# A change to a kernel

A Trainium2 kernel in raw Bass. Each change is traced through the code before it is run; then its result is given, and at the end why.

## The inputs

From the reference program:

~~~python
D_MODEL = 1024
BATCH = 1
SEQ = 512
DEPTH = 1
D_SC = 512
SC_KERNEL = 3
D_POOL = 512
POOL_WINDOWS = (2, 4, 8, 16)
N_POOL_GROUPS = 4
POOL_GROUP = D_POOL // N_POOL_GROUPS
POOL_OUT_GROUP = D_MODEL // N_POOL_GROUPS
D_CONF = 512
CONF_KERNEL = 31
N_DIFF_HEADS = 4
DIFF_HEAD_DIM = 64
D_DIFF_QK = N_DIFF_HEADS * 2 * DIFF_HEAD_DIM
D_DIFF_V = N_DIFF_HEADS * 2 * DIFF_HEAD_DIM
Q_BLOCK = 128
N_BRANCHES = 4
N_IN = 3 * D_SC + D_POOL + 2 * D_CONF + 2 * D_DIFF_QK + D_DIFF_V + N_BRANCHES * D_MODEL
D_FF = 2816
FFN_KERNEL = 3
EPS = 1e-6
_first_inputs = first_inputs
_narrow_inputs = first_inputs
GDN_HEADS = 8
GDN_HEAD_DIM = 64
GDN_WIDTH = GDN_HEADS * GDN_HEAD_DIM
GDN_CONV = 4
GDN_CHUNK = 64
RWKV_HEADS = 8
RWKV_HEAD_DIM = 64
RWKV_WIDTH = RWKV_HEADS * RWKV_HEAD_DIM
DECAY_LORA = 64
ICLR_LORA = 64
GATE_LORA = 160
RWKV_COLS = 3 * RWKV_WIDTH + DECAY_LORA + ICLR_LORA + GATE_LORA
D_IN = 3 * GDN_WIDTH + GDN_WIDTH + 2 * GDN_HEADS + RWKV_COLS + 2 * D_MODEL
def setup_inputs(seed=0):
    out = dict(first_inputs(seed))
    for name, value in second_inputs(seed + 1).items():
        if name != "x":
            out[name + "_2"] = value
    for name, value in third_inputs(seed + 2).items():
        if name != "x":
            out[name + "_3"] = value
    return out
def setup_inputs(seed=0):
    import zlib
    import numpy as np
    out = dict(_drawn_inputs(seed))
    spreads = {}
    factors = {'gla_norm_w_3': 7.984,
     'a_log_f_3': 15.733,
     'd_skip_3': 64.0,
     'conv_b_3': 3.526,
     'dt_bias_f_3': 6.243,
     'dt_bias_b_3': 5.582,
     'a_log_b_3': 6.359,
     'ssm_norm_w_3': 3.505,
     'norm2_w_3': 4.302}
    for name, (base, spread) in spreads.items():
        noise = np.random.default_rng([zlib.crc32(name.encode()), seed]).standard_normal(out[name].shape)
        drawn = base * np.exp(spread * noise) if base else spread * noise
        out[name] = __import__('jax').numpy.asarray(drawn.astype(out[name].dtype))
    for name, factor in factors.items():
        out[name] = (out[name] * factor).astype(out[name].dtype)
    return out
~~~

## The kernel

This version passes the check below. Parts that the changes do not touch are left out, as marked.

~~~python
import math
from contextlib import ExitStack
import numpy as np
import concourse.bass as bass
from concourse import mybir
F32 = mybir.dt.float32
F32R = mybir.dt.float32r
I32 = mybir.dt.int32
ALU = mybir.AluOpType
ACT = mybir.ActivationFunctionType
AX_X = mybir.AxisListType.X
P = 128
T = 512
# ... lines 14 to 19 left out
CTX = 256
# ... lines 21 to 101 left out
def stage_rstd(nc, core, src, dst, per, ones, count, eps, toks=T):
# ... lines 103 to 108 left out
        acc = s.ps("acc", [P, 4, 512])
# ... lines 110 to 145 left out
        acc = s.ps("acc", [P, banks, 512])
# ... lines 147 to 209 left out
def keep_warm(nc, core, bank, times):
    for _ in range(times):
        nc.tensor.matmul(bank, core.ones[:], core.pick[:].rearrange("p q c -> p (q c)"), start=True,
                         stop=True)
# ... lines 214 to 233 left out
class Feed:
    def __init__(self, nc, core, s, first, last, raw=3, cut=4):
        self.nc, self.core, self.deep, self.cut = nc, core, raw, cut
        self.base = core.pieces.index(first)
# ... lines 238 to 288 left out
    def __init__(self, nc, core, s, owner, gain, acc, parts=None, mod=None, squares=None, bufs=None):
        self.nc, self.core, self.gain, self.acc, self.parts, self.mod = nc, core, gain, acc, parts, mod
# ... lines 291 to 310 left out
    def scalar(self, act):
        act.wait_ge(self.inverted, 1)
        self.nc.scalar.activation(self.rstd[:], self.rstd[:], ACT.Sqrt).then_inc(self.rooted, 1)
        if self.parts is None:
            return
        for k in range(DT):
            act.wait_ge(self.scaled, k + 1)
            if self.mod is None:
                ins = self.nc.scalar.activation(self.parts[0][:, k], self.buf[:, k % 3], ACT.Copy)
            else:
                ins = self.nc.scalar.activation(self.parts[0][:, k], self.buf[:, k % 3], ACT.Identity,
                                                bias=self.mod[1][:, k:k + 1])
            ins.then_inc(self.cut, 1)
# ... lines 324 to 336 left out
        v, core = self.nc.vector, self.core
# ... lines 338 to 372 left out
        self.nc, self.core, self.acc, self.chunks = nc, core, acc, chunks
# ... lines 374 to 433 left out
def stage_ffn(nc, core, feed, h, tag, gain, mod=None, conv=None, conv_up=False, scale=None, squares=False,
# ... lines 435 to 439 left out
    with ExitStack() as ctx:
# ... lines 441 to 444 left out
        acc, low = s.ps("acc", [P, 4, 512]), s.ps("low", [P, 2, 512])
# ... lines 446 to 456 left out
        with nc.Block() as block:
# ... lines 458 to 470 left out
            def _(pe):
                steps = 0
                norm.tensor(pe)
                keep_warm(nc, core, ada_acc[:], 6)
# ... lines 475 to 621 left out
def stage_norm(nc, core, src, gain, mod=None, toks=T, dst=None, parts=None, start=()):
# ... lines 623 to 665 left out
    def __init__(self, nc, core, s, feed, x, acc, jobs, half=None, width=64, ready=None, slots=None):
        self.nc, self.core, self.feed, self.x, self.acc, self.jobs = nc, core, feed, x, acc, jobs
# ... lines 668 to 709 left out
    def scalar(self, act, upto):
        a = self.nc.scalar
        for t in self.turns("act", upto):
            name, j, kind, to, by = self.jobs[t]
            cols = self.core.piece_shapes[self.core.pieces.index((name, j))][1]
            src = self.acc[:cols, t % 2, :self.toks]
            out = to if kind in self.KEPT else self.out[:cols, self.slot[t], :self.toks]
            self.feed.done(act, name, j)
            if kind not in self.KEPT and self.turn[t]:
                act.wait_ge(self.stored[self.slot[t]], 16 * self.turn[t])
            if kind == "keep":
                a.activation(to, src, ACT.Copy, scale=by).then_inc(self.act_free, 1)
            if kind == "copy":
                a.activation(out, src, ACT.Copy).then_inc(self.act_free, 1)
            if kind == "tanh":
                a.activation(out, src, ACT.Tanh, scale=0.5).then_inc(self.act_free, 1)
            if kind == "silu":
                n = self.count(t, self.SHAPED)
                if n > 2:
                    act.wait_ge(self.shaped, n - 2)
                a.activation(out, src, ACT.Copy, scale=0.5).then_inc(self.tapped, 1)
                a.activation(self.bend[:, n % 2], src, ACT.Tanh, scale=0.5).then_inc(self.act_free, 1)
            if kind == "conv":
                a.activation(out, src, ACT.Identity, scale=self.half[:, 4 * by + 2:4 * by + 3],
                             bias=self.half[:, 96 + by:97 + by]).then_inc(self.tapped, 1)
            if kind == "mix":
                a.activation(out, src, ACT.Copy, scale=by[0][:cols]).then_inc(self.tapped, 1)
            if kind == "taps":
                a.activation(out, src, ACT.Copy, scale=self.half[:, 4 * by + 3:4 * by + 4]).then_inc(self.tapped, 1)
            if t:
                self.bend_tile(act, t - 1)
            self.feed.ahead(act, name, j)
        if self.at["act"] == len(self.jobs) and upto > len(self.jobs):
            self.bend_tile(act, len(self.jobs) - 1)
# ... lines 744 to 804 left out
    def sync(self, sp, upto):
        for t in self.turns("sp", upto):
            name, j, _, _, _ = self.jobs[t]
            self.feed.load(sp, self.feed.index(name, j) + self.feed.cut + self.feed.deep - 1)
            if t >= 2:
                self.store(sp, t - 2)
        if self.at["sp"] == len(self.jobs) and upto > len(self.jobs):
            for t in range(max(len(self.jobs) - 2, 0), len(self.jobs)):
                self.store(sp, t)
    def store(self, sp, t):
        name, j, kind, to, _ = self.jobs[t]
        if kind in self.KEPT:
            return
        cols = to.shape[0]
        if kind in self.SHAPED:
            sp.wait_ge(self.shaped, self.count(t, self.SHAPED))
        else:
            sp.wait_ge(self.act_free, self.count(t, ("keep", "copy", "tanh", "silu")))
        sp.dma_start(to, self.out[:cols, self.slot[t], :self.toks]).then_inc(self.stored[self.slot[t]], 16)
    def all_stored(self, sp):
        for n in range(self.slots):
            many = sum(job[2] not in self.KEPT and slot == n for job, slot in zip(self.jobs, self.slot))
            if many:
                sp.wait_ge(self.stored[n], 16 * many)
def stage_branch(nc, core, feed, name, y, merged, gates, first=False):
    n_in = y.shape[1]
    per = max(n_in // DT, 1)
    with ExitStack() as ctx:
        s = core.scope(nc, ctx, "branch")
        y_hi, y_lo = split_tiles(s, "y", [P, n_in, T])
        gin, part = s.sb("gin", [P, 4, T]), s.sb("part", [P, 2, T])
        acc = s.ps("acc", [P, 4, 512])
        cut, lesser, freed, gated = (s.sem(n) for n in ("cut", "lesser", "freed", "gated"))
        gate_in = [s.sem(f"gate_in{n}") for n in range(4)]
        end = feed.index(name, DT * per - 1) + 1
        with nc.Block() as block:
            @block.sync
            def _(sp):
                for m in range(DT):
                    feed.load(sp, feed.index(name, m * per) + feed.deep)
                    if m >= 4:
                        sp.wait_ge(freed, m - 3)
                    sp.dma_start(gin[:, m % 4], gates[m * P:(m + 1) * P]).then_inc(gate_in[m % 4], 16)
                feed.load(sp, end + feed.cut - 1 + feed.deep)
            @block.gpsimd
            def _(pool):
                feed.split_lo(pool, end + feed.cut - 1)
            @block.scalar
            def _(act):
                for k in range(n_in):
                    nc.scalar.activation(y_hi[:, k], y[:, k], ACT.Copy).then_inc(cut, 1)
                    if k % 3 == 0:
                        feed.split_hi(act, min(feed.index(name, 0) + k // 3 + 1, feed.index(name, 0) + feed.cut))
                for m in range(DT * per - 1):
# ... lines 859 to 864 stand in the diff
                    for k in range(n_in):
                        if k % DT == 0:
                            w_hi, w_lo = feed.take(pe, name, m * per + k // DT)
                        if m == 0:
                            pe.wait_ge(lesser, k + 1)
                        last = product(nc, acc[:, m % 4], (w_hi[:, k % DT], w_lo[:, k % DT]), (y_hi[:, k], y_lo[:, k]),
                                       k == 0, k == n_in - 1)
                        if k % DT == min(n_in, DT) - 1:
                            feed.spent(last)
            @block.vector
            def _(dve):
                v = nc.vector
                for k in range(n_in):
                    dve.wait_ge(cut, k + 1)
                    v.tensor_tensor(y_lo[:, k], y[:, k], y_hi[:, k].bitcast(F32), ALU.subtract).then_inc(lesser, 1)
                for m in range(DT):
                    feed.done(dve, name, m * per + per - 1)
                    dve.wait_ge(gate_in[m % 4], 16 * (m // 4 + 1))
                    if not first and m >= 2:
                        dve.wait_ge(gated, m - 1)
                    to = merged[:, m] if first else part[:, m % 2]
                    v.scalar_tensor_tensor(out=to, in0=gin[:, m % 4], scalar=1.0, in1=acc[:, m % 4], op0=ALU.add,
                                           op1=ALU.mult).then_inc(freed, 1)
                    if not first:
                        dve.wait_ge(freed, m + 1)
                        v.tensor_tensor(merged[:, m], merged[:, m], part[:, m % 2], ALU.add).then_inc(gated, 1)
def stage_merge(nc, core, feed, name, h, merged, gain):
    with ExitStack() as ctx:
        s = core.scope(nc, ctx, "merge")
        acc, by = s.ps("acc", [P, 4, 512]), s.sb("by", [P, DT])
        cut, lesser, added, squared, sq_added, ready = (
            s.sem(n) for n in ("cut", "lesser", "added", "squared", "sq_added", "ready"))
        end = feed.index(name, DT - 1) + 1
        with nc.Block() as block:
            @block.sync
            def _(sp):
                feed.load(sp, end + feed.cut - 1 + feed.deep)
            @block.gpsimd
            def _(pool):
                feed.split_lo(pool, end + feed.cut - 1)
            @block.scalar
            def _(act):
                for k in range(DT):
                    nc.scalar.activation(h[0][:, k], merged[:, k], ACT.Copy).then_inc(cut, 1)
                    if k % 2 == 0:
                        feed.split_hi(act, feed.index(name, 0) + k // 2 + 1)
                for m in range(DT):
                    if m < DT - 1:
                        feed.ahead(act, name, m)
# ... lines 914 to 950 left out
def stage_first_mixer(nc, core, feed, h, outer, x_loaded):
# ... lines 952 to 955 left out
    acc, score = outer.ps("acc", [P, 2, 512]), outer.ps("score", [P, 4, 512])
# ... lines 957 to 990 left out
    with nc.Block() as block:
        @block.sync
        def _(sp):
# ... lines 994 to 997 left out
            for i in range(4 * DT):
# ... lines 999 to 1005 left out
                sp.dma_start(gin[:, slot], core.dram["gates"][i * P:(i + 1) * P]).then_inc(gate_in[slot], 16)
                feed.load(sp, feed.index(*piece_of(i // DT, i % DT)) + feed.cut + feed.deep)
            feed.load(sp, end + feed.cut - 1 + feed.deep)
        @block.gpsimd
        def _(pool):
            nc.gpsimd.memset(pad[:, :, :taps - 1], 0.0).then_inc(made, 1)
            nc.gpsimd.memset(mask[:], 0.0).then_inc(made, 1)
            pool.wait_ge(made, 2)
            nc.gpsimd.affine_select(out=mask[:], in_=mask[:], pattern=[[-1, P]], compare_op=ALU.is_ge,
                                    fill=-1e30, base=0, channel_multiplier=1).then_inc(made, 1)
            feed.split_lo(pool, end + feed.cut - 1)
        @block.tensor
        def _(pe):
            def dense(d):
                name, j = ROWS1[d]
                w_hi, w_lo = feed.take(pe, name, j)
                if d >= 2:
                    pe.wait_ge({"A": act_free, "D": dve_free}[TAKER1[d - 2]], TAKER1[:d - 1].count(TAKER1[d - 2]))
                for c in range(DT):
                    last = product(nc, acc[:, d % 2], (w_hi[:, c], w_lo[:, c]), (h[0][:, c], h[1][:, c]), c == 0,
                                   c == DT - 1)
                feed.spent(last)
            def qk_sums(j):
                pe.wait_ge(sq, j + 1)
                if j >= 2:
                    pe.wait_ge(meaned, j - 1)
                nc.tensor.matmul(score[:, j % 2], core.halves[:], core.sq[:, j % 2], start=True, stop=True
                                 ).then_inc(sums, 1)
            def scores(n):
                hd, b = UNITS1[n]
                if n >= 2:
                    pe.wait_ge(exped, 2 * (n - 1))
                for m in range(2):
                    at = slice(64 * m, 64 * m + 64)
                    nc.tensor.matmul(score[:, 2 * (n % 2) + m, :(b + 1) * P], qk[at, hd, b * P:(b + 1) * P],
                                     qk[at, 4 + hd, :(b + 1) * P], start=True, stop=True).then_inc(scored, 1)
            def turn(n):
                _, b = UNITS1[n]
                pe.wait_ge(mixed, n + 1)
                pe.wait_ge(turned_copied, n) if n else pe.wait_ge(v_free, 4)
                for c in range(b + 1):
                    last = nc.tensor.transpose(turn_[:, c], attn[:, n % 2, c * P:(c + 1) * P], core.ident[:])
                last.then_inc(turned, 1)
            def out(n):
                hd, b = UNITS1[n]
                pe.wait_ge(turned_copied, n + 1)
                if n:
                    pe.wait_ge(out_copied, n)
                for c in range(b + 1):
# ... lines 1055 to 1062 stand in the diff
                    dense(j)
                if j:
                    qk_sums(j - 1)
            qk_sums(7)
            banks = [score[:, 2], score[:, 3], turn_[:].rearrange("p c t -> p (c t)"), out_[:]]
            for i in range(4):
                w_hi, w_lo = feed.take(pe, "v", i)
                for k in range(2):
                    for t in range(4):
                        at = slice(t * P, (t + 1) * P)
                        last = product(nc, banks[t], (h[0][:, 2 * i + k, at], h[1][:, 2 * i + k, at]),
                                       (w_hi[:, k], w_lo[:, k]), i + k == 0, 2 * i + k == DT - 1)
                feed.spent(last)
            for d in range(8, 16):
                dense(d)
                if d == 9:
                    pe.wait_ge(lam_in, 1)
                    pe.wait_ge(meaned, 8)
                    nc.tensor.matmul(score[:, 0, 0:2], core.ones[0:64, :], lam[0:64, 0:2], start=True, stop=True
                                     ).then_inc(lam_sum, 1)
            pe.wait_ge(normed, 8)
            pe.wait_ge(lam_exp, 1)
            scores(0)
            pe.wait_ge(v_free, 4)
            scores(1)
            for n in range(16):
                dense(16 + 2 * n)
                turn(n)
                if n + 2 < 16:
                    scores(n + 2)
                dense(17 + 2 * n)
                out(n)
            for d in range(48, 64):
                dense(d)
                if d in (50, 53):
                    for hd in (0, 1) if d == 50 else (2, 3):
                        pe.wait_ge(d_sq, hd + 1)
                        nc.tensor.matmul(score[:, hd], core.ones[:], core.sq[:, hd % 2], start=True, stop=True
                                         ).then_inc(d_sums, 1)
                if d == 55:
                    pe.wait_ge(tapped, 4 * taps)
                    for j in range(4):
                        last = nc.tensor.matmul(out_[:], core.ones[:], conf[:, j], start=j == 0, stop=j == 3)
                    last.then_inc(c_sums, 1)
                if d == 59:
                    for j in range(4):
                        pe.wait_ge(c_sq, j + 1)
                        last = nc.tensor.matmul(turn_[:].rearrange("p c t -> p (c t)"), core.ones[:],
                                                attn[:, j % 2] if j < 2 else core.sq[:, j % 2], start=j == 0,
# ... lines 1112 to 1142 left out
        def _(act):
            a = nc.scalar
            def evict(d):
                name, j = ROWS1[d]
                if TAKER1[d] == "A":
# ... lines 1148 to 1158 left out
                    if name == "g1":
# ... lines 1160 to 1163 left out
                        act.dma_start(core.dram["gates"][j * P:(j + 1) * P], gate[:, j % 2]).then_inc(stored[j % 2], 16)
# ... lines 1165 to 1465 left out
def first_block(nc, core):
    with ExitStack() as ctx:
        s = core.scope(nc, ctx, "first")
# ... lines 1469 to 1492 left out
        many = r.shape[-1] if len(r.shape) == 2 else r.shape[1] * r.shape[2]
# ... lines 1494 to 1498 left out
def stage_delta_rows(nc, core, feed, h, ps, a, mod, keep):
# ... lines 1500 to 1502 left out
    with ExitStack() as ctx:
# ... lines 1504 to 1509 left out
        rows_ = Rows(nc, core, s, feed, h, ps[:, 0:2], jobs, taps_, ready=norm.lesser)
# ... lines 1511 to 1517 left out
        with nc.Block() as block:
# ... lines 1519 to 1553 left out
            def _(pe):
# ... lines 1555 to 1571 left out
                keep_warm(nc, core, ps[:, 1], 7)
# ... lines 1573 to 1663 left out
        rows_ = Rows(nc, core, s, feed, h, ps[:, 0:2], jobs)
# ... lines 1665 to 1669 left out
        after = [7 + 6 * (n + 1) // NC64 for n in range(NC64)]
# ... lines 1671 to 1855 left out
def stage_rwkv_prepare(nc, core, feed, h, ps, a, keep):
# ... lines 1857 to 1861 left out
    with ExitStack() as ctx:
        s = core.scope(nc, ctx, "rwkv")
        jobs = [("z2", j, "silu", dram["z"][Z2["z"] + j * P:Z2["z"] + (j + 1) * P], None) for j in range(4)]
        jobs += [("g2", j, "tanh", dram["gates"][j * P:(j + 1) * P], None) for j in range(16)]
        rows_ = Rows(nc, core, s, feed, h, ps[:, 0:2], jobs, slots=2)
        many = len(jobs)
# ... lines 1868 to 2095 left out
        rows_ = Rows(nc, core, s, feed, h_ctx, ps[:, 0:2], jobs, ready=ctx_lesser)
        many, inv_out = len(jobs), keep["inv_out"]
# ... lines 2098 to 2445 left out
def second_block(nc, core):
    dram = core.dram
    gates = dram["gates"]
    shift1, scale1, gate1, shift2, scale2, gate2 = (core.mod[:, 0, 8 * n:8 * n + 8] for n in range(6))
    with ExitStack() as ctx:
        s = core.scope(nc, ctx, "second")
        feed = Feed(nc, core, s, ("lo2", 0), ("down2", DOWNS - 1))
        with ExitStack() as inner:
# ... lines 2454 to 2457 left out
                ps = s2.ps("ps", [P, 8, 512])
# ... lines 2459 to 2470 left out
            stage_branch(nc, core, feed, "gdn2", a[:, 0], merged, gates[0:D], first=True)
            stage_branch(nc, core, feed, "rwkv2", a[:, 8], merged, gates[D:2 * D])
# ... lines 2473 to 2486 left out
        self.nc, self.core, self.acc, self.toks, self.chunk, self.b = nc, core, acc, toks, chunk, b
# ... lines 2488 to 2493 left out
    def sync(self, sp, lr):
        for d, name in enumerate(("gla_up_f", "gla_up_b")):
            sp.dma_start(self.low[:, d], lr[RANK * d:RANK * (d + 1)]).then_inc(self.loaded, 16)
            sp.dma_start(self.up[:, d], self.core.dram[name]).then_inc(self.loaded, 16)
# ... lines 2498 to 2505 left out
    def scalar(self, act, d):
        act.wait_ge(self.negated, d + 1)
        self.nc.scalar.activation(self.e[:], self.e[:], ACT.Exp).then_inc(self.acted, 1)
        act.wait_ge(self.acted, 2 * d + 1)
        self.nc.scalar.activation(self.e[:], self.e[:], ACT.Ln, bias=1.0).then_inc(self.acted, 1)
# ... lines 2511 to 2542 left out
def stage_third_begin(nc, core, feed, h, ps, keep, mod, v_tok):
# ... lines 2544 to 2548 left out
    with ExitStack() as ctx:
# ... lines 2550 to 2553 left out
        rows_ = Rows(nc, core, s, feed, h, ps[:, 0:2], jobs, ready=lesser)
# ... lines 2555 to 2559 left out
        gates = LogGates(nc, core, s, s, ps[:, 6:8].rearrange("p a (b c) -> p (a b) c", c=CTX), CTX, CTX, b)
# ... lines 2561 to 2566 left out
        with nc.Block() as block:
            @block.sync
            def _(sp):
                feed.load(sp, feed.deep)
                gates.sync(sp, dram["zc"][ZC["lr"]:ZC["lr"] + 32])
# ... lines 2572 to 2588 left out
            def _(pe):
# ... lines 2590 to 2609 left out
                keep_warm(nc, core, ps[:, 1], 7)
                rows_.tensor(pe, 2)
                gates.tensor(pe, 0)
                rows_.tensor(pe, 5)
                gates.tensor(pe, 1)
# ... lines 2615 to 2633 left out
            def _(act):
# ... lines 2635 to 2645 left out
                gates.scalar(act, 0)
                rows_.scalar(act, 5)
                gates.scalar(act, 1)
# ... lines 2649 to 2662 left out
            def _(dve):
# ... lines 2664 to 2693 left out
                gates.vector_edges(dve)
                gates.vector_bias(dve, 0)
                gates.vector_sum(dve, 0)
                gates.vector_bias(dve, 1)
                gates.vector_sum(dve, 1)
                dve.wait_ge(gates.summed, 8)
# ... lines 2700 to 2726 left out
    def scalar(self, act):
        act.wait_ge(self.negated, 1)
        self.nc.scalar.activation(self.u[:self.parts], self.low[:self.parts], ACT.Exp).then_inc(self.exped, 1)
# ... lines 2730 to 2754 left out
        self.nc, self.core, self.acc, self.toks, self.chunk = nc, core, acc, toks, chunk
# ... lines 2756 to 2772 left out
    def scalar(self, act):
        self.nc.scalar.activation(self.rate[:], self.core.v("a_log_3")[:64], ACT.Exp).then_inc(self.rated, 1)
        self.soft.scalar(act)
# ... lines 2776 to 2816 left out
        rows_ = Rows(nc, core, s, feed, h, ps[:, 0:2], jobs, half)
        many, early = len(jobs), 14
# ... lines 2819 to 2916 left out
                sizes.vector_last(dve)
                rows_.vector(dve, 3)
                sizes.vector_copies(dve)
                for j in range(20):
                    dve.wait_ge(raws[j % 4], 16 * (j // 4 + 1))
                    v.tensor_scalar(x(j), raw[:, j % 4], core.v("conv_w_3", 4 * j + 2), core.v("conv_b_3", j),
                                    ALU.mult, ALU.add).then_inc(step, 1)
                    for r, (tap, lag) in enumerate(((0, 2), (1, 1), (3, -1))):
                        dve.wait_ge(step, 4 * j + r + 1)
                        src, to = ((raw[:, j % 4, :CTX - lag], x(j)[:, lag:]) if lag > 0 else
                                   (raw[:, j % 4, 1:], x(j)[:, :CTX - 1]))
                        v.scalar_tensor_tensor(out=to, in0=src, scalar=core.v("conv_w_3", 4 * j + tap), in1=to,
                                               op0=ALU.mult, op1=ALU.add).then_inc(step, 1)
                    rows_.vector(dve, min(3 + (j + 1) // 2, early - 1))
                dve.wait_ge(total_in, 16)
                v.tensor_tensor(w[:], total[:].unsqueeze(1).broadcast_to([P, 2, 64]), cum_tok[:], ALU.subtract
                                ).then_inc(diffed, 1)
                dve.wait_ge(exped, 1)
                v.tensor_tensor(w[:], w[:], dt_tok[:], ALU.mult).then_inc(ready, 1)
                dve.wait_ge(ready, 1)
                for n in range(8):
                    g, d = n // 2, n % 2
                    rows_.vector(dve, behind(n))
                    if d == 0:
                        for t in range(2):
                            dve.wait_ge(turned, 2 * g + t + 1)
                            if g:
                                dve.wait_ge(product_, 2 * g)
                            v.tensor_copy(x_tok[:, t], ps[:, 2 + 2 * t:4 + 2 * t].rearrange("p a b -> p (a b)")[
                                :, :5 * P]).then_inc(copied, 1)
                        dve.wait_ge(copied, 2 * g + 2)
                    if n >= 2:
                        dve.wait_ge(product_, n - 1)
                    for t in range(2):
                        by = w[:, t, 32 * d + 8 * g:32 * d + 8 * g + 8].unsqueeze(2).broadcast_to([P, 8, 64])
                        v.tensor_tensor(xw[:, d, t].rearrange("p (h c) -> p h c", c=64),
                                        x_tok[:, t, :512].rearrange("p (h c) -> p h c", c=64), by, ALU.mult
                                        ).then_inc(weighted, 1)
                rows_.vector(dve, many + 1)
def stage_third_gates(nc, core, feed, h, ps, jobs, half, b, by_tok):
    dram = core.dram
    dt_tok, cum_tok, ecum, edges = by_tok
    with ExitStack() as ctx:
        s = core.scope(nc, ctx, "lgate")
        rows_ = Rows(nc, core, s, feed, h, ps[:, 0:2], jobs, half)
        gates = LogGates(nc, core, s, s, ps[:, 2:6], T, P, b)
        sizes = StepSizes(nc, core, s, s, ps[:, 6:8], T, P, dt_tok, cum_tok, dram["cum"], dram["edge"])
        many, edges_in, raised, raised_out = len(jobs), s.sem("edges_in"), s.sem("raised"), s.sem("raised_out")
        with nc.Block() as block:
            @block.sync
# ... lines 2967 to 2973 stand in the diff
                sp.dma_start(dram["ecum"], sizes.work).then_inc(raised_out, 16)
                rows_.sync(sp, many + 1)
                rows_.all_stored(sp)
                sp.wait_ge(raised_out, 16)
            @block.gpsimd
            def _(pool):
                feed.split_lo(pool, feed.index(*jobs[-1][:2]) + feed.cut)
            @block.tensor
            def _(pe):
                rows_.tensor(pe, 1)
                gates.tensor(pe, 0)
                rows_.tensor(pe, 3)
                gates.tensor(pe, 1)
                rows_.tensor(pe, many - 2)
                sizes.tensor(pe)
                rows_.tensor(pe, many)
            @block.scalar
            def _(act):
# ... lines 2992 to 3002 stand in the diff
                rows_.scalar(act, many + 1)
            @block.vector
            def _(dve):
                gates.vector_edges(dve)
                gates.vector_bias(dve, 0)
                sizes.vector_first(dve)
                rows_.vector(dve, 1)
                gates.vector_sum(dve, 0)
                rows_.vector(dve, 2)
                sizes.vector_last(dve, lambda odd: rows_.vector(dve, {7: 4, 3: 5}.get(odd, 0)))
                gates.vector_bias(dve, 1)
                rows_.vector(dve, many - 4)
                gates.vector_sum(dve, 1)
                rows_.vector(dve, many - 2)
                sizes.vector_copies(dve)
                rows_.vector(dve, many + 1)
def stage_third_levels(nc, core, feed, h, ps, jobs, half, qk, b, attn):
    with ExitStack() as ctx:
        s = core.scope(nc, ctx, "levels")
        rows_ = Rows(nc, core, s, feed, h, ps[:, 0:2], jobs, half)
        q, k = qk[:, 0:4], qk[:, 4:8]
        x = s.sb("x", [P, 3, 4, T])
        masks = s.sb("masks", [P, 2 * GLA_LEVELS + 1, P], I32)
        loaded, diffed, exped, weighted, product_, taken, cleared = (
            s.sem(n) for n in ("loaded", "diffed", "exped", "weighted", "product", "taken", "cleared"))
        rounds = [(d, n) for d in range(2) for n in range(GLA_LEVELS)]
        many = len(jobs)
        def upto(i):
            return min(many * (i + 1) // len(rounds) + 1, many)
        def sides(n, tile):
            w = 2 << n
            both = tile.rearrange("p h (m w) -> p (h m) w", w=w)
            return both[:, :, :w // 2], both[:, :, w // 2:]
        with nc.Block() as block:
            @block.sync
            def _(sp):
                sp.dma_start(masks[:], core.dram["masks"]).then_inc(loaded, 16)
                rows_.sync(sp, many + 1)
                rows_.all_stored(sp)
            @block.gpsimd
            def _(pool):
                for i, (d, n) in enumerate(rounds):
                    if i >= 3:
                        pool.wait_ge(product_, 4 * (i - 1))
                    left, right = sides(n, x[:, i % 3])
                    bl, br = sides(n, b[:, d])
                    at = 1 << n
                    mid = br[:, :, 0:1] if d else bl[:, :, at - 1:at]
                    mid = mid.broadcast_to(list(bl.shape))
# ... lines 3052 to 3113 left out
def stage_third_gla(nc, core, feed, h, ps, jobs, tiles, merged, ssm):
# ... lines 3115 to 3118 left out
    with ExitStack() as ctx:
        s = core.scope(nc, ctx, "mix")
        rows_ = Rows(nc, core, s, feed, h, ps[:, 0:2], jobs)
# ... lines 3122 to 3124 left out
        many = len(jobs)
# ... lines 3126 to 3132 left out
        with nc.Block() as block:
            @block.sync
            def _(sp):
# ... lines 3136 to 3163 left out
                for n in range(3):
                    ssm.load_e(sp, 0, n)
# ... lines 3166 to 3170 left out
            def _(pe):
# ... lines 3172 to 3178 left out
                        last = nc.tensor.transpose(ps[:, 2, at], kd[:, hd, d, at], core.ident[:])
                    last.then_inc(turned, 1)
                def products(hd):
                    pe.wait_ge(copied, 2 * hd + 2)
                    for m in range(6):
                        n, i, d = 6 * hd + m, m // 2, m % 2
                        if n >= 2:
                            pe.wait_ge(advanced, n - 1)
                        nc.tensor.matmul(ps[:, 6 + d, :256], k_tok[:, hd, d, now(d, i)],
                                         v_tok[:, now(d, i), hd * 256:(hd + 1) * 256], start=True, stop=True
                                         ).then_inc(product_, 1)
                def mix(hd):
                    pe.wait_ge(advanced, 6 * hd + 6)
                    pe.wait_ge(scaled, 2)
                    for e in range(2):
                        n = 2 * hd + e
                        if n >= 2:
                            pe.wait_ge(gained, n - 1)
                        to = slice(hd * 256 + e * P, hd * 256 + (e + 1) * P)
                        for c in range(4):
                            at = slice(c * P, (c + 1) * P)
                            nc.tensor.matmul(ps[:, 4 + e, at], v_tok[:, c, to], attn[:, hd, c], start=True, stop=False)
                            for d in range(2):
                                last = nc.tensor.matmul(ps[:, 4 + e, at], states[:, hd % 2, d, c, e * P:(e + 1) * P],
                                                        b[:, d, hd, at], start=False, stop=d == 1)
                        last.then_inc(mixed, 1)
                def sums(hd):
                    for e in range(2):
                        pe.wait_ge(squared, 2 * hd + e + 1)
                        last = nc.tensor.matmul(ps[32 * hd:32 * hd + 32, 3], core.ones[:, 48:80], sq[:, e],
                                                start=e == 0, stop=e == 1)
                    last.then_inc(summed, 1)
                rows_.tensor(pe, 2)
                turn(0, 0)
                turn(0, 1)
                for hd in range(4):
                    products(hd)
                    if hd < 3:
                        turn(hd + 1, 0)
                    rows_.tensor(pe, 3 + hd)
                    if hd < 3:
                        turn(hd + 1, 1)
                    if hd:
                        sums(hd - 1)
                    mix(hd)
                rows_.tensor(pe, many - 1)
                sums(3)
                rows_.tensor(pe, many)
                pe.wait_ge(rooted, 1)
                pe.wait_ge(advanced, 24)
# ... lines 3229 to 3234 stand in the diff
                def square(hd):
                    for e in range(2):
                        n = 2 * hd + e
                        act.wait_ge(mixed, n + 1)
                        if hd:
                            act.wait_ge(summed, hd)
                        a.activation(sq[:, e], ps[:, 4 + e], ACT.Square).then_inc(squared, 1)
                for d in range(2):
                    act.wait_ge(diffed, d + 1)
                    a.activation(kd[:, :, d], kd[:, :, d], ACT.Exp).then_inc(exped, 1)
                    a.activation(b[:, d], b[:, d], ACT.Exp).then_inc(exped, 1)
                rows_.scalar(act, 1)
                a.activation(edge[:], edge[:], ACT.Exp).then_inc(exped, 1)
                rows_.scalar(act, 2)
                for hd in range(4):
                    rows_.scalar(act, 3 + hd)
                    square(hd)
                rows_.scalar(act, many - 1)
                act.wait_ge(inverted, 1)
                a.activation(mean[:], mean[:], ACT.Sqrt).then_inc(rooted, 1)
                rows_.scalar(act, many + 1)
            @block.vector
            def _(dve):
                v = nc.vector
                def copy(hd):
                    for d in range(2):
                        dve.wait_ge(turned, 2 * hd + d + 1)
                        v.tensor_copy(k_tok[:, hd, d].rearrange("p c n -> p (c n)"), ps[:, 2]).then_inc(copied, 1)
                def advance(hd):
                    dve.wait_ge(start_in[hd % 2], 32 * (hd // 2 + 1))
                    if hd >= 2:
                        dve.wait_ge(mixed, 2 * (hd - 1))
                    for m in range(6):
                        n, i, d = 6 * hd + m, m // 2, m % 2
                        dve.wait_ge(product_, n + 1)
                        if i:
                            dve.wait_ge(advanced, n - 1)
                        v.scalar_tensor_tensor(out=states[:, hd % 2, d, now(d, i + 1)],
                                               in0=states[:, hd % 2, d, now(d, i)],
                                               scalar=edge[:, d, hd, now(d, i):now(d, i) + 1], in1=ps[:, 6 + d, :256],
                                               op0=ALU.mult, op1=ALU.add).then_inc(advanced, 1)
                def gain(hd):
                    dve.wait_ge(r_in[hd], 16)
                    for e in range(2):
                        n = 2 * hd + e
                        dve.wait_ge(mixed, n + 1)
                        dve.wait_ge(squared, n + 1)
                        v.scalar_tensor_tensor(out=merged[:, n], in0=ps[:, 4 + e], scalar=core.v("gla_norm_w", e),
                                               in1=kd[:, hd, e], op0=ALU.mult, op1=ALU.mult).then_inc(gained, 1)
# ... lines 3284 to 3312 left out
class SsmLoads:
# ... lines 3314 to 3334 left out
    def load_e(self, sp, g, n):
        by = self.dram["ecum"].rearrange("(d g j k) t -> d g k j t", d=2, g=4, j=4)
        c, d, place = n // 2, n % 2, (8 * g + n) % 3
        for k in range(2):
            sp.dma_start(self.e[place][half(k)], spread(by[d, g, k, :, c * P:(c + 1) * P], 64)
                         ).then_inc(self.e_in[place], 16)
def stage_load(nc, core, pairs, start=(), started=None, earlier=None):
# ... lines 3342 to 3358 left out
class Branches:
    def __init__(self, nc, core, s, feed, h, acc, merged, gates):
        self.nc, self.core, self.feed, self.h, self.acc, self.merged, self.gates = nc, core, feed, h, acc, merged, gates
# ... lines 3362 to 3420 left out
    def sync_gates(self, sp, evicted):
        for q in range(self.gates_loaded, min(evicted + 2, 3 * DT)):
# ... lines 3423 to 3425 left out
            sp.dma_start(self.core.sq[:, q % 2], self.gates[m * P:(m + 1) * P]).then_inc(self.gate_in[q % 2], 16)
            self.gates_loaded = q + 1
    def sync(self, sp, done):
        self.feed.load(sp, self.begin + done + self.feed.cut + self.feed.deep - 1)
    def scalar(self, act, done):
        self.feed.split_hi(act, self.begin + done + self.feed.cut)
# ... lines 3432 to 3450 left out
def stage_third_ssm(nc, core, feed, h, ps, merged, by_tok, loads):
    dram = core.dram
    dt_tok, cum_tok, ecum, edges = by_tok
    with ExitStack() as ctx:
# ... lines 3455 to 3461 left out
        dense = Branches(nc, core, s, feed, h, ps, merged, dram["gates"])
# ... lines 3463 to 3474 left out
            return sum(FILL3[a][b][c] for a, b, c in spots if (a, b, c) <= (g, part, k))
        def pieces_by(g, part, k):
            return dense.whole(tiles_by(g, part, k))
        def before(g, part):
            return dense.whole(sum(FILL3[a][b][c] for a, b, c in spots if (a, b) < (g, part)))
        def x_place(j):
            return x[:, j] if j < 2 else xw[:, j - 2]
        def head(d, g):
            return slice(32 * d + 8 * g, 32 * d + 8 * g + 8)
        def chunk(n):
            return 3 - n // 2 if n % 2 else n // 2
        with nc.Block() as block:
            @block.sync
            def _(sp):
                def load_x(g, j):
                    if g and j < 2:
                        sp.wait_ge(x_turned, 4 * g + j - 3)
                    elif g:
                        sp.wait_ge(product_, 6 * g + j - 4)
                    loads.load_x(sp, g, j, x_place(j))
                def load_bc(g):
                    if g:
                        sp.wait_ge(grammed, g)
                        sp.wait_ge(b_turned, g)
                    if g >= 2:
                        sp.wait_ge(inter_ready, 4 * (g - 1))
                    loads.load_b(sp, g)
                    loads.load_c(sp, g)
                def load_cum(g, n):
                    if 8 * g + n >= 4:
                        sp.wait_ge(intra_ready, 8 * g + n - 3)
                    loads.load_cum(sp, g, n)
                def load_start(g):
                    if g:
                        sp.wait_ge(inter_ready, 4 * g)
                    loads.load_start(sp, g)
                def load_e(g, n):
                    sp.wait_ge(read, 8 * g + n - 2)
                    loads.load_e(sp, g, n)
                def load_gate(g, j):
                    n = 4 * g + j
                    if n >= 2:
                        sp.wait_ge(gated, n - 1)
                    sp.dma_start(xg[:, j % 2], dram["xbc"][n * P:(n + 1) * P]).then_inc(xz_in[j % 2], 16)
                    sp.dma_start(z[:, j % 2], dram["z"][Z3["z"] + n * P:Z3["z"] + (n + 1) * P]
                                 ).then_inc(xz_in[j % 2], 16)
                for g in range(4):
                    dense.sync_gates(sp, pieces_by(g - 1, 1, 2) if g else 0)
                    dense.sync(sp, before(g, 0))
# ... lines 3524 to 3529 stand in the diff
                    dense.sync_gates(sp, pieces_by(g, 0, 0))
                    if g < 3:
                        load_bc(g + 1)
                        load_x(g + 1, 0)
                        load_x(g + 1, 1)
                    dense.sync_gates(sp, pieces_by(g, 0, 2))
                    dense.sync_gates(sp, pieces_by(g, 0, 4))
                    dense.sync(sp, before(g, 1))
                    if g < 3:
                        load_x(g + 1, 2)
                        load_x(g + 1, 3)
                    load_cum(g, 4)
                    load_cum(g, 5)
                    load_e(g, 3)
                    load_e(g, 4)
                    load_cum(g, 6)
                    load_cum(g, 7)
                    load_e(g, 5)
                    dense.sync_gates(sp, before(g, 1))
                    dense.sync(sp, pieces_by(g, 1, 0))
                    dense.sync_gates(sp, pieces_by(g, 1, 0))
                    load_e(g, 6)
                    load_e(g, 7)
                    dense.sync_gates(sp, pieces_by(g, 1, 1))
                    for j in range(2):
                        load_gate(g, j)
                    for n in range(2 if g < 3 else 0):
                        load_cum(g + 1, n)
                    for n in range(2, 4 if g < 3 else 0):
# ... lines 3559 to 3566 stand in the diff
                    dense.sync_gates(sp, q)
                    dense.sync(sp, q)
            @block.gpsimd
            def _(pool):
                def mask(g, c):
                    n = 2 * c + 1
                    pool.wait_ge(exped, 8 * g + n + 1)
                    nc.gpsimd.tensor_tensor(seg[:, n % 4], seg[:, n % 4], cb[:, 1, c:c + 1].broadcast_to([P, 8, P]),
                                            ALU.mult).then_inc(masked[1], 1)
                for d in range(2):
                    nc.gpsimd.memset(tri[:, d], 1.0).then_inc(masked_tri, 1)
                    pool.wait_ge(masked_tri, 2 * d + 1)
                    nc.gpsimd.affine_select(out=tri[:, d], in_=tri[:, d], pattern=[[-1, P] if d else [1, P]],
                                            compare_op=ALU.is_ge, fill=0.0, base=0, channel_multiplier=1 if d else -1
                                            ).then_inc(masked_tri, 1)
                for g in range(4):
                    dense.pool(pool, pieces_by(g, 0, 2))
                    pool.wait_ge(cb_made, 2 * g + 2)
                    mask(g, 0)
                    dense.pool(pool, pieces_by(g, 0, 3))
                    mask(g, 1)
                    dense.pool(pool, pieces_by(g, 0, 4))
                    mask(g, 2)
                    dense.pool(pool, pieces_by(g, 1, 0))
                    mask(g, 3)
                    dense.pool(pool, pieces_by(g, 1, 2))
                for q in range(2 * DT, 3 * DT):
                    dense.pool(pool, q)
            @block.tensor
            def _(pe):
                def fill(g, part, k):
                    dense.tensor(pe, tiles_by(g, part, k))
                def sums(g):
                    for j in range(4):
                        pe.wait_ge(squared, 4 * g + j + 1)
                        last = nc.tensor.matmul(ps[:, 5], core.ones[:], squares[j], start=j == 0, stop=j == 3)
                    last.then_inc(summed, 1)
                for g in range(4):
                    pe.wait_ge(bc_in, 32 * (g + 1))
                    if g:
                        pe.wait_ge(read, 8 * g - 2)
                    for c in range(4):
                        at = slice(c * P, (c + 1) * P)
                        last = nc.tensor.matmul(ps[:, 3, at], b[:, at], c_[:, g % 2, at], start=True, stop=True)
                    last.then_inc(grammed, 1)
                    for c in range(4):
                        at = slice(c * P, (c + 1) * P)
                        last = nc.tensor.transpose(ps[:, 2, at], b[:, at], core.ident[:])
                    last.then_inc(b_turned, 1)
# ... lines 3616 to 3737 left out
            def _(dve):
# ... lines 3739 to 3743 left out
                def low_parts(first, tiles):
                    for j in range(tiles):
                        n = first + j
# ... lines 3747 to 3879 left out
def third_block(nc, core):
    dram = core.dram
    z, gates = dram["z"], dram["gates"]
    mod = core.mod[:, 1]
    shift1, scale1, gate1, shift2, scale2, gate2 = (mod[:, 8 * n:8 * n + 8] for n in range(6))
    gate_rows = [("g3", j, "tanh", gates[j * P:(j + 1) * P], None) for j in range(16)]
# ... lines 3886 to 3901 left out
            ps = s1.ps("ps", [P, 8, 512])
# ... lines 3903 to 3930 left out
        core = Core(nc, ctx, dram, vec_at, vec_cols)
# ... lines 3932 to 4090 left out
SCRATCH = {
    "z": (8192, T), "gates": (GATE_ROWS, T), "feat": (512 * len(F2), T), "hn": (HN, C64),
# ... lines 4093 to 4113 left out
~~~

## The check

Each version is built for the chip and then run in the instruction-level simulator with its race detector on. The run must end, and the outputs must be finite and agree with the reference within bounds. A version can fail by a data race, a semaphore race, a deadlock, NaN or inf, wrong values, a read of memory that it has not written, or a refusal by the build. The simulator fills memory that was never written with NaN and refuses most reads of bytes that still belong to an earlier tile. The race detector takes semaphore waits and drains, with what follows from them, as order. Queue order serves between TensorE's matmuls and transposes, except in the row-tile case below; on another engine it does not order a compute instruction's write after an earlier compute instruction's read, whatever the distance. It also counts as data races, when nothing orders them, two engines on one PSUM bank and 32-partition quadrant, reads included; two matmuls from different row tiles of one tiling mode into one bank and quadrant; and two Pool instructions in which different Q7 cores both read or both write the same 16 partitions, the cores being counted from each operand's start partition. A wait on an engine's compute instruction covers its earlier compute instructions. Most reads of SBUF or PSUM bytes last written under another tensor's name are refused, padding included.

## Change 1, to the kernel above

~~~diff
--- before.py
+++ after.py
@@ -859,6 +859,8 @@
                     feed.ahead(act, name, m)
             @block.tensor
             def _(pe):
+                if first:
+                    keep_warm(nc, core, acc[:, 3], 5)
                 for m in range(DT):
                     if m >= 4:
                         pe.wait_ge(freed, m - 3)
@@ -1055,8 +1057,9 @@
                     last = nc.tensor.matmul(out_[:, :P], v_tok[:, c, hd * P:(hd + 1) * P], attn_t[:, c],
                                             start=c == 0, stop=c == b)
                 last.then_inc(out_ready, 1)
+            keep_warm(nc, core, acc[:, 1], 6)
             norm.tensor(pe)
-            keep_warm(nc, core, acc[:, 1], 7)
+            keep_warm(nc, core, acc[:, 1], 8)
             pair(pe, feed, ROWS1[:2], norm.lesser, (acc[:, 0], acc[:, 1]), h)
             for j in range(1, 8):
                 if j >= 2:
@@ -2967,7 +2970,7 @@
             def _(sp):
                 gates.sync(sp, dram["z"][Z3["lr"]:Z3["lr"] + 32])
                 sizes.sync_first(sp, dram["z"][Z3["dt"]:Z3["dt"] + 64])
-                rows_.sync(sp, many // 2 + 1)
+                rows_.sync(sp, many - 2)
                 sizes.sync_last(sp)
                 sp.dma_start(edges[:], spread(dram["edge"])).then_inc(edges_in, 16)
                 sp.wait_ge(raised, 1)
@@ -2992,11 +2995,10 @@
                 rows_.scalar(act, 1)
                 gates.scalar(act, 0)
                 sizes.scalar(act)
-                rows_.scalar(act, many - 4)
-                gates.scalar(act, 1)
-                rows_.scalar(act, many - 3)
+                rows_.scalar(act, many - 2)
                 act.wait_ge(sizes.summed, 2)
                 nc.scalar.activation(sizes.work, sizes.cum[:], ACT.Exp).then_inc(raised, 1)
+                gates.scalar(act, 1)
                 rows_.scalar(act, many)
                 act.wait_ge(edges_in, 16)
                 nc.scalar.activation(ecum[:], edges[:], ACT.Exp).then_inc(raised, 1)
@@ -3229,6 +3231,7 @@
                 pe.wait_ge(gained, 8)
                 for hd in range(4):
                     nc.tensor.matmul(ps[:, 4 + hd], core.pick[:, hd], mean[:], start=True, stop=True).then_inc(wide, 1)
+                keep_warm(nc, core, ps[:, 3], 6)
             @block.scalar
             def _(act):
                 a = nc.scalar
@@ -3524,6 +3527,8 @@
                     if g:
                         for j in range(2, 4):
                             load_gate(g - 1, j)
+                        for n in range(3):
+                            load_e(g, n)
                     else:
                         load_x(0, 2)
                         load_x(0, 3)
@@ -3559,8 +3564,6 @@
                         load_cum(g + 1, n)
                     if g < 3:
                         load_start(g + 1)
-                        for n in range(3):
-                            load_e(g + 1, n)
                 for j in range(2, 4):
                     load_gate(3, j)
                 for q in range(2 * DT, 3 * DT):
~~~

### Trace

1. Hunks in order.
- `stage_branch`: five warm matmuls into `acc[:, 3]` when `first`.
- `stage_first_mixer`: six warm matmuls into `acc[:, 1]` before `norm.tensor`, and eight instead of seven after it.
- `stage_third_gates`, SP: `rows_.sync(sp, many // 2 + 1)` becomes `many - 2`.
- `stage_third_gates`, Activation: rows now run to `many - 2`, then comes the `raised` Exp, then `gates.scalar(act, 1)`.
- `stage_third_gla`: six warm matmuls into `ps[:, 3]` after the `wide` matmuls.
- - `stage_third_ssm`, SP: `load_e(g + 1, 0..2)` moves from the end of group g to the start of group g+1, behind `load_gate(g, 2..3)`.

2. `stage_branch`. The operands are `core.ones[:]` and `core.pick` flattened from "p q c". `stage_ffn` uses the same pair for a full bank, so 512 fp32 columns fill one 2 KiB bank, which is legal. Bank 3 is next written at m=3, k=0 with a start flag (`k == 0`). The Trainium skill's PSUM page says such a matmul clears the bits and overwrites, and that matmuls complete in order. The Vector engine's first read of bank 3 is behind `feed.done(dve, name, 3 * per + per - 1)`, which follows later PE work. No other engine touches bank 3 before that. The warm matmuls increment nothing, so `feed.spent` counts are unchanged. This closes on `k == 0`.

3. First mixer. Are `core.ones` and `core.pick` ready before `norm.tensor`? Their writer is in omitted lines. The old warm run came after the norm's waits, while the new one precedes every printed PE wait. If a preceding block made the constants, they are ordered. Does the norm sum sit in `acc[:, 1]`? If it does, its own first matmul starts the group later in PE order, and its reader comes after that. The run after the norm existed before and only goes from seven to eight matmuls. `pair` then writes `acc[:, 1]` on the same queue. What remains here is the unprinted readiness of the constants.

4. `stage_third_gates`, SP. At the last turn, t = many-3, `feed.load` goes to t + cut + deep - 1 and then `store(sp, many - 5)` runs. That store waits on `shaped` or `act_free`. Activation's turn many-3 calls `feed.ahead`, four pieces on, inside the loaded range. It may also wait for an older slot's store. With three slots that is the store of many-6, issued at SP turn many-4. The old bound `many // 2 + 1` would leave SP waiting on `raised` with fewer stores made, so the longer bound supplies what the longer Activation run needs. `sizes.sync_last` is later now. The printed Activation waits before `raised` are on `sizes.summed`, which the Vector engine's `vector_last` presumably raises, so SP need not reach `sync_last` first.

5. Activation against Vector in this stage. Vector runs `rows_.vector(dve, many - 4)`, then `gates.vector_sum(dve, 1)`, then `rows_.vector(dve, many - 2)`. `vector_sum(1)` needs the logarithm from `gates.scalar(act, 1)`. Activation now runs turns many-4 and many-3 before that call. Does either turn need Vector's turn many-4?
- PE turn many-3 reuses the bank of job many-5, which Vector's finished turn many-5 covers.
- Activation turn many-3 calls `bend_tile(act, many - 4)`. For a conv or taps job this would need Vector's taps on job many-4, which lie behind `vector_sum(1)`. That would be a cycle.
- For silu, `act.wait_ge(self.shaped, n - 2)` asks for the shaped result two SHAPED jobs back, many-5 if all are shaped. Vector may shape that one only in its next turn, also behind the sum.
- For keep, copy or tanh jobs neither wait exists, since only `act_free` is involved.

6. The kinds of the last jobs of this stage are built in omitted lines, and `bend_tile` and `Rows.vector` are omitted too. `stage_third_levels` takes `qk` as input, so `keep` rows for q and k have to be finished by the end of this stage at the latest, and may stand at the end of this list. The cycle is possible but not shown by the printed lines.

7. Data order of the moved Exp. It reads `sizes.cum` after `act.wait_ge(sizes.summed, 2)` and writes `sizes.work`, and both lines are kept. The first `raised` increment still comes from this Exp. The second comes from the `ecum` Exp behind `edges_in`, and SP's `edges` DMA is issued before `sp.wait_ge(raised, 1)`. `raised` therefore counts 1 then 2 on one engine, with no ambiguous increment. `gates.scalar(1)` works on `gates.e`, a different tensor, and keeps its waits on `negated` and `acted`. PE's `gates.tensor(pe, 1)` is after `rows_.tensor(pe, 3)` and unaffected. `rows_.scalar(act, many)` follows, so the final turn order is complete.

8. `stage_third_gla`. `ps[:, 3]` holds the sums from `sums(hd)`, in four 32-partition quadrants. `pe.wait_ge(rooted, 1)` precedes the `wide` matmuls. `rooted` follows `inverted`, which follows forming `mean` from the sums, so the read of bank 3 is complete before the warm writes. The warm output is at partitions 0 to 127 of bank 3, while the Vector engine's closing work uses `wide` results in banks 4 to 7. Those banks differ, so no bank × quadrant collision follows. The next stage writes `ps[:, 3]` on PE with start flags.

9. `load_e` move. Old order at the end of g: `load_start(g+1)`, then `load_e(g+1, 0..2)` with waits `read` >= 8g+6, 8g+7 and 8g+8. The next iteration then did gate syncs and `load_gate(g, 2..3)`. New order: the gate syncs and gate loads first, then the same three loads with the same waits. For g=1 they wait for 6, 7 and 8. The places `(8 * g + n) % 3` are 2, 0 and 1, and the sequence per place is unchanged, so each `e_in[place]` still gets 32 per load in order. `load_e(g, 3)` still comes later, after `load_cum(g, 5)`. Group 0's loads come from `stage_third_gla`'s `for n in range(3)`, so g=0 correctly skips them. Groups 1, 2 and 3 are each loaded once.

10. Can the move form a cycle? `load_gate(g-1, 2)` waits for `gated` >= 4g-3, and `load_gate(g-1, 3)` for 4g-2. If Vector gated tiles 0 and 1 of group g-1 only after using e(g, 0), SP would stall. Their inputs are loaded in the previous group's tail and belong to finished output of g-1, so gating at the start of g is the natural place. The Vector lines are omitted. The `read` waits of 8g-2 to 8g are on the previous group's reads, so the transfers do not overwrite live data.

11. Weighing. The warm matmuls are safe in `stage_branch` and `stage_third_gla`. No printed line shows a race, a count mismatch or an illegal operand. The riskiest new access is Activation running two row turns past Vector's `rows_.vector(dve, many - 4)` before `gates.scalar(act, 1)`. It closes if those jobs are keep, copy or tanh jobs. The riskiest new memory access is the warm write to `ps[:, 3]`, closed by `pe.wait_ge(rooted, 1)`. The forecast is a pass, with a deadlock as the main alternative.

Verdict before the run: it passes the check (chance of passing: 60 in 100).

### Result

The version passed the check.

## Why change 1 passed

A near version deadlocked:

~~~text
DeadlockException: Deadlock detected!
simulate(): machine quiescent with 7 timeline(s) still parked — deadlock:
  Core 0: SP waits for ACT, ACT waits for SP.
  Core 0: SP is stuck at I-21540 (DMACopy, kernel.py:2977): lgate27_raised (Sem238) is 0 and must be >= 1. ACT I-21924 (Activation, kernel.py:3000) would add 1, but comes 2 instructions after I-21921, where ACT is stuck; 1 more instruction would add to it.
  Core 0: ACT is stuck at I-21921 (EventSemaphore, just before kernel.py:266): third22_feed_loaded0 (Sem124) is 256 and must be >= 272. SP I-21542 (DMACopy, kernel.py:258) would add 16, but comes 1 instruction after I-21540, where SP is stuck; 47 more instructions would add to it.
[cut]
~~~

From that version to this one:

~~~diff
--- before.py
+++ after.py
@@ -2971,5 +2971,5 @@
                 gates.sync(sp, dram["z"][Z3["lr"]:Z3["lr"] + 32])
                 sizes.sync_first(sp, dram["z"][Z3["dt"]:Z3["dt"] + 64])
-                rows_.sync(sp, many // 2 + 1)
+                rows_.sync(sp, many - 2)
                 sizes.sync_last(sp)
                 sp.dma_start(edges[:], spread(dram["edge"])).then_inc(edges_in, 16)
~~~

The riskiest place is `stage_third_gates`. Activation now runs `rows_.scalar(act, many - 2)` before the Exp that first raises `raised`, while SP stops at `sp.wait_ge(raised, 1)` before its last `rows_.sync`. Each Activation row turn ends in `self.feed.ahead(act, name, j)`, which needs weight pieces that only SP's `feed.load` inside `rows_.sync` issues.

`rows_.sync(sp, many - 2)` issues the loads for those turns before SP reaches the wait.

The near version kept `many // 2 + 1`. Its message shows the cycle: Activation waits for `third22_feed_loaded0` at 256, needing 272. The load that adds 16 is SP I-21542, one instruction behind I-21540, which waits for `lgate27_raised`. That increment is Activation I-21924, behind the stuck wait.

The kernel before the change had the same short SP bound, but Activation ran only to `many - 3` before `raised`, one turn less. Likely that turn made the difference: 272 - 256 is one load. `many` and the body of `ahead` are not printed.

The rule is from the code and the message: a queue executes in order, so an increment behind a wait cannot feed the other queue's wait ahead of it.

On a chip. No chip run of this version is shown, and a pass in the simulator leaves that open.

The trace in hindsight. Step 4 decided it: it found `feed.ahead` "inside the loaded range". Its account of the old bound, "fewer stores made", misses the message's cause, a weight load not issued. Also false in step 4: "The printed Activation waits before `raised` are on `sizes.summed`". `rows_.scalar` also prints `act.wait_ge(self.stored[self.slot[t]], ...)` and calls `feed.done` and `feed.ahead`; the near version stuck in a feed wait.

"With three slots" is a guess, as the signature prints `slots=None` and the lines that turn it into a number are left out. Steps 3, 5, 6 and 10 rested on left-out lines. The pass settles in the simulator their doubts: readiness of the constants, the bent job kinds before `gates.scalar(act, 1)`, and the `gated` cycle.

To carry over. When one engine's work is moved ahead of an increment that the DMA-issuing queue waits for, check that every load that work needs is issued before that wait, by comparing the loop bounds on both queues.
